# A change to a kernel

A Trainium2 kernel in Tile. Each change is traced through the code before it is run; then its result is given, and at the end why.

## The inputs

From the reference program:

~~~python
D_MODEL = 1024
BATCH = 1
SEQ = 1024
DEPTH = 2
GRID_W = 64
CTX_LEN = 256
N_EVEN = (DEPTH + 1) // 2
N_ODD = DEPTH // 2
EPS = 1e-6
ROPE_BASE = 10000.0
F32 = jnp.float32
S5_WIDTH = D_MODEL // 2
S5_GROUP = 16
S5_GROUPS = S5_WIDTH // S5_GROUP
S5_STATE = 64
MLA_HEADS = 8
MLA_NOPE = 64
MLA_ROPE = 32
MLA_V = 64
MLA_Q_RANK = D_MODEL // 4
MLA_KV_RANK = D_MODEL // 8
ATT_BLOCK = 128
EVEN_SIZES = (S5_WIDTH, MLA_Q_RANK, MLA_KV_RANK, MLA_ROPE)
EVEN_IN = sum(EVEN_SIZES)
EVEN_MIX = S5_WIDTH + MLA_HEADS * MLA_V
RET_HEADS = 4
RET_DK = 128
RET_DV = 128
RET_CHUNK = 128
RET_QK = RET_HEADS * RET_DK
RET_VW = RET_HEADS * RET_DV
RET_DECAY_OFFSETS = (0.0, 0.5)
HG_HEADS = 4
HG_DK = 128
HG_DV = 128
HG_CHUNK = 64
HG_QK = HG_HEADS * HG_DK
HG_VW = HG_HEADS * HG_DV
ODD_SIZES = (RET_QK, RET_QK, RET_VW, RET_VW, HG_QK, HG_QK, HG_QK, HG_VW, HG_VW)
ODD_IN = sum(ODD_SIZES)
ODD_MIX = RET_VW + HG_VW
D_FF = -(-8 * D_MODEL // (3 * 256)) * 256
~~~

The reference program's inputs, by name, type and shape:

~~~text
x: float32 [1, 1024, 1024]
c: float32 [1, 1024]
ctx: float32 [1, 256, 1024]
c_ctx: float32 [1024]
w_mod: float32 [2, 1024, 6144]
b_mod: float32 [2, 6144]
norm1_g: float32 [2, 1024]
norm2_g: float32 [2, 1024]
ffn_w1: float32 [2, 1024, 2816]
ffn_w3: float32 [2, 1024, 2816]
ffn_w2: float32 [2, 2816, 1024]
w_in_even: float32 [1, 1024, 928]
w_out_even: float32 [1, 1024, 1024]
s5_a_re: float32 [1, 2, 32, 64]
s5_a_im: float32 [1, 2, 32, 64]
s5_log_dt: float32 [1, 2, 32]
s5_b_re: float32 [1, 2, 32, 64, 16]
s5_b_im: float32 [1, 2, 32, 64, 16]
s5_c_re: float32 [1, 2, 32, 16, 64]
s5_c_im: float32 [1, 2, 32, 16, 64]
s5_d: float32 [1, 512]
s5_w_glu: float32 [1, 512, 512]
mla_q_norm: float32 [1, 256]
mla_w_uq: float32 [1, 256, 768]
mla_kv_norm: float32 [1, 128]
mla_w_ukv: float32 [1, 128, 1024]
w_in_odd: float32 [1, 1024, 4608]
w_out_odd: float32 [1, 1024, 1024]
ret_gn: float32 [1, 512]
hg_lb_logits: float32 [2, 512]
hg_gn: float32 [1, 512]
final_norm: float32 [1024]
~~~

## The kernel

This version passes the check below. Parts that the changes do not touch are left out, as marked.

~~~python
import itertools
import math
import types
import concourse.bass as bass
import concourse.tile as tile
from concourse import mybir
F32 = mybir.dt.float32
F32R = mybir.dt.float32r
I32 = mybir.dt.int32
AF = mybir.ActivationFunctionType
ALU = mybir.AluOpType
AX = mybir.AxisListType
PSUM = bass.MemoryType.PSUM
DRAM = bass.MemoryType.DRAM
P = 128
D = 1024
KT = D // P
CTX = 256
LAT = 1024
T = CTX + LAT
KS = 1
GROUP = 2000
DFF = 2816
NF = DFF // P
EPS = 1e-6
SEGS = ((0, 256, 1), (256, 512, 0), (768, 512, 0))
# ... lines 27 to 29 left out
NCH = T // 8
def build(tc, a):
    nc = tc.nc
    V, S, G, PE, Q = nc.vector, nc.scalar, nc.gpsimd, nc.tensor, nc.sync
    SC = 96.0 ** -0.5
    def tt(e, out, in0, in1, op):
        return e.tensor_tensor(out=out, in0=in0, in1=in1, op=op)
    def stt(out, in0, scalar, in1, op0, op1):
        return V.scalar_tensor_tensor(out=out, in0=in0, scalar=scalar, in1=in1, op0=op0, op1=op1)
    con = tc.alloc_tile_pool(name="con", bufs=1)
    big = tc.alloc_tile_pool(name="big", bufs=1)
    xpool = [None]
    def xa_tile(shape, dt, name):
        if xpool[0] is not None:
            xpool[0].release()
        xpool[0] = tc.alloc_tile_pool(name="xa_" + name, bufs=1, side="right", reuse_waits="tile")
        return xpool[0].tile(shape, dt, name=name)
    dram = tc.alloc_tile_pool(name="dram", bufs=1, space=DRAM)
    ident = con.tile([P, P], F32, name="ident")
    Q.dma_start(out=ident, in_=a["ident"])
    cols = con.tile([P, 64], F32, name="cols")
    Q.dma_start(out=cols, in_=a["cols"])
# ... lines 52 to 60 left out
    Q.dma_start(out=bmod, in_=a["bmod"])
    mod = con.tile([P, 2, 6, 2, KT], F32, name="mod")
# ... lines 63 to 68 left out
    Q.dma_start(out=cin, in_=a["cin"])
    cst = con.tile([P, KT, 32], F32, name="cst")
    V.memset(cst, 0.0)
    S.activation(out=cst[:, :, 0:2], in_=cin, func=AF.Silu)
# ... lines 73 to 76 left out
    S.activation(out=lb[:, 1:3], in_=lb[:, 1:3], func=AF.Exp)
    tt(V, lb[:, 2], lb[:, 1], lb[:, 2], ALU.add)
    V.reciprocal(out=lb[:, 2], in_=lb[:, 2])
    tt(V, lb[:, 0], lb[:, 1], lb[:, 2], ALU.mult)
    V.tensor_scalar(out=lb[:, 1], in0=lb[:, 0], scalar1=-1.0, scalar2=1.0, op0=ALU.mult, op1=ALU.add)
    def mod_done(l, part, ps, pp):
        sb = con.tile([P, 256], F32, name="modsb", tag="msb")
        S.copy(out=sb, in_=ps)
# ... lines 85 to 95 left out
        ps = []
        for k in range(KT):
            def step(split=False, k=k):
                if not ps:
                    ps.append(pp.tile([P, 256], F32, name="psmod", tag="mod", bufs=1))
                w = next(wp)
                Q.dma_start(out=w, in_=a["w_mod"][l, k * P:(k + 1) * P, part * D:part * D + D])
                def mm():
                    for j in range(4):
                        PE.matmul(ps[0][32 * j:32 * j + 32, :], cst[:, k, :], w[:, j * 256:(j + 1) * 256],
                                  start=(k == 0), stop=(k == KT - 1), tile_position=(0, 32 * j))
                    if k == KT - 1:
                        mod_done(l, part, ps[0], pp)
                if split:
                    return mm
                mm()
            yield step
    def mod_groups(l, raw, pp):
        for part in range(6):
# ... lines 115 to 132 left out
    def rsqrt(out, src, n, scale=1.0):
        v = con.tile([P, 8], F32, name="rsv", tag="rsv", bufs=2)[:, :n]
        V.tensor_scalar(out=v, in0=src, scalar1=scale, scalar2=EPS, op0=ALU.mult, op1=ALU.add)
        tt(G, out, v, nhalf[:, :n], ALU.pow)
    def rstd_col(acc, n, width, pp, tag="aux", bufs=1):
# ... lines 138 to 141 left out
        rs = con.tile([P, 4], F32, name="rs", tag="rs", bufs=3)[:, :n // P]
        rsqrt(rs, pc[:, 0:2 * (n // P):2], n // P)
        return rs
    def rstd_bc(rs, n, pp, tag="aux", bufs=1):
        pr = pp.tile([P, 512], F32, name="prow", tag=tag, bufs=bufs)
# ... lines 147 to 151 left out
    def split(e_hi, hi, lo, src):
        if e_hi is S:
            S.copy(out=hi, in_=src)
        else:
            e_hi.tensor_copy(out=hi, in_=src)
        tt(V, lo, src, hi.bitcast(F32), ALU.subtract)
    def norm_parts(x, pr, l, ps_, pa, hi, lo, wp, seg, tag="sq", bufs=3, width=512):
        t0, n, m = seg
        tms = {}
        def part(i, k):
            sh = mod[:, l, ps_, m, k:k + 1]
            h, g = hi[:, k, t0:t0 + n], lo[:, k, t0:t0 + n]
            if i == 0:
                tms[k] = wp.tile([P, width], F32, name="tm", tag=tag, bufs=bufs)[:, :n]
                stt(tms[k], x[:, k, t0:t0 + n], mod[:, l, pa, m, k:k + 1], pr, ALU.mult, ALU.mult)
                return
            tm = tms[k]
            if i == 1 and k % 2:
                S.activation(out=tm, in_=tm, func=AF.Identity, bias=sh)
                S.copy(out=h, in_=tm)
            elif i == 1:
                S.activation(out=h, in_=tm, func=AF.Identity, bias=sh)
            elif k % 2:
                tt(G, g, tm, h.bitcast(F32), ALU.subtract)
            else:
                stt(g, tm, sh, h.bitcast(F32), ALU.add, ALU.subtract)
        return part
    def norm_apply(x, pr, l, ps_, pa, hi, lo, wp, seg, tag="sq", bufs=2, width=512):
        part = norm_parts(x, pr, l, ps_, pa, hi, lo, wp, seg, tag, bufs, width)
# ... lines 181 to 187 left out
        PE.matmul(ps, wh, xh, start=start, stop=False)
        PE.matmul(ps, wh, xl, start=False, stop=False)
        PE.matmul(ps, wl, xh, start=False, stop=stop)
# ... lines 191 to 193 left out
        return V.tensor_scalar(out=out, in0=in0, scalar1=s1, scalar2=s2, op0=op0, op1=op1)
# ... lines 195 to 220 left out
        are, aim = prm[:, 0], prm[:, 1]
        dt, w1, w2, w3, mag = [new() for _ in range(5)]
# ... lines 223 to 228 left out
        k, r, r2, sn, cs = [new() for _ in range(5)]
# ... lines 230 to 252 left out
        V.reciprocal(out=den, in_=den)
# ... lines 254 to 275 left out
        V.tensor_copy(out=L12[:, 1, 1], in_=pwi[:, 8])
# ... lines 277 to 318 left out
        Q.dma_start(out=m_d[:, d, :, g0:g0 + 4].rearrange("p i g j k -> p i (g j k)"), in_=bm)
# ... lines 320 to 345 left out
        Q.dma_start(out=dk, in_=a["s5_mask"])
# ... lines 347 to 363 left out
    pp = tc.alloc_tile_pool(name="p1", bufs=1, reuse_waits="tile", space=PSUM)
    wp = tc.alloc_tile_pool(name="w1", bufs=1, reuse_waits="tile")
    prm = sa.tile([P, 3, 32], F32, name="prm")
    Q.dma_start(out=prm, in_=a["s5_a"])
# ... lines 368 to 375 left out
        t0, n, m = seg
        Q.dma_start(out=x[:, :, t0:t0 + n], in_=a["xT"][:, :, t0:t0 + n])
    early = wp.tile([P, 5120], F32, name="early", tag="early")
    ring = itertools.cycle([early[:, D * i:D * i + D] for i in range(4)])
    us = itertools.cycle([early[:, 4096 + 512 * i:4608 + 512 * i] for i in range(2)])
    def wev(src, raws=None):
        wh = wp.tile([P, KT, P], F32R, name="wh", tag="wh", bufs=3)
        wl = wp.tile([P, KT, P], F32R, name="wl", tag="wl", bufs=3)
# ... lines 384 to 386 left out
        for i, raw in enumerate(raws):
# ... lines 388 to 394 left out
    def wev_all(src, raws=None):
# ... lines 396 to 399 left out
        def __init__(self, seg):
            self.seg, self.k = seg, 0
            self.acc = xpool[0].tile([P, 512], F32, name="acc", bufs=2)
        def step(self, n):
            t0, w, m = self.seg
            for k in range(self.k, self.k + n):
                src = x[:, k, t0:t0 + w]
                if k == 0:
                    S.activation(out=self.acc[:, :w], in_=src, func=AF.Square)
                else:
                    sq = xpool[0].tile([P, 512], F32, name="sq", bufs=3)
                    S.activation(out=sq[:, :w], in_=src, func=AF.Square)
                    tt(V, self.acc[:, :w], self.acc[:, :w], sq[:, :w], ALU.add)
            self.k += n
        def col(self):
            return rstd_col(self.acc, self.seg[1], 0, pp, "pt")
    def mm_k(ps, w, seg, k):
        t0, n, m = seg
        mm3(ps, w[0][:, k, :], w[1][:, k, :], hh[:, k, t0:t0 + n], hl[:, k, t0:t0 + n], k == 0, k == KT - 1)
    def proj_mm(w, seg):
        ps = pp.tile([P, 512], F32, name="psmm", tag="mm", bufs=3)[:, :seg[1]]
# ... lines 421 to 424 left out
        t0, n, m = seg
        uS = next(us)[:, :n].rearrange("p (s n) -> p s n", s=8)
        S.copy(out=uS.rearrange("p s n -> p n s")[:, :, ::-1], in_=ps.rearrange("p (n s) -> p n s", s=8))
        Q.dma_start(out=u_d[:, i, :, t0 // 8:(t0 + n) // 8].rearrange("s c n -> c s n"), in_=uS)
# ... lines 429 to 431 left out
        for _ in range(n):
# ... lines 433 to 436 left out
        for _ in range(n):
# ... lines 438 to 441 left out
        t0, n, m = seg
# ... lines 443 to 447 left out
        rs = None
# ... lines 449 to 468 left out
        return rs, [(i, ps[i], seg) for i in range(3)]
    with tc.manual_schedule():
        load_x(SEGS[0])
        st = [Stats(seg) for seg in SEGS[:2]]
        st[0].step(8)
        m1, m0 = [list(mod_steps(0, part, ring, pp)) for part in (1, 0)]
        for step in m1[:3]:
            step()
        rs = st[0].col()
        for step in m1[3:6]:
            step()
        pr = rstd_bc(rs, CTX, pp)
        s5p = s5_powers(sa)
        next(s5p)
        for step in m1[6:]:
            step()
        for step in m0[:7]:
# ... lines 486 to 495 left out
        Q.dma_start(out=bcb[:, :, 0:512], in_=a["s5_bc"][:, 0:2].rearrange("p f g k -> p f (g k)"))
        Q.dma_start(out=bcc[:, :, 0:512], in_=a["s5_bc"][:, 2:4].rearrange("p f g k -> p f (g k)"))
# ... lines 498 to 506 left out
        rs, prev = three(w, SEGS[0], pr, [], st[1].col, after0)
        fl(2)
        st.append(Stats(SEGS[2]))
        pr = rstd_bc(rs, 512, pp)
        fm(2)
        rs, prev = three(w, SEGS[1], pr, prev, st[2].col, lambda k: st[2].step(2 if k == 0 else 1 if k < 7 else 0))
        pr = rstd_bc(rs, 512, pp)
        fm(4)
        _, prev = three(w, SEGS[2], pr, prev, None, lambda k: None)
# ... lines 516 to 529 left out
        for _ in range(n):
# ... lines 531 to 533 left out
    def raw():
        return sb.tile([P, KT, P], F32, name="wraw", tag="raw", bufs=3)
# ... lines 536 to 543 left out
        Q.dma_start(out=ug[16 * s:16 * s + 16], in_=u_d[s].rearrange("t (g k) n -> k (t g) n", k=16))
    Q.dma_start(out=ug_d, in_=ug)
    s5q(2)
    def lat_norm(seg):
        t0, n, m = seg
# ... lines 549 to 561 left out
    ws = [wev_all(a["w_even"][4 + i], [raw()]) for i in range(3)]
    for si, seg in enumerate(SEGS):
# ... lines 564 to 569 left out
    Q.dma_start(out=rope, in_=a["rope_m"])
    wkr = wp.tile([P, KT, 2, 64], F32R, name="wkr", tag="wh", bufs=3)
    rw = raw()[:, :, 0:64]
    Q.dma_start(out=rw, in_=a["w_kr"])
    split(S, wkr[:, :, 0], wkr[:, :, 1], rw)
    for (t0, n, m) in SEGS:
        ps = pp.tile([P, 512], F32, name="psmm", tag="mm", bufs=3)
# ... lines 577 to 583 left out
        S.copy(out=kt2[0:64, :n], in_=ps[64:128, :n])
# ... lines 585 to 590 left out
        S.copy(out=kt2[0:32, :n].bitcast(F32R), in_=kt1[0:32, :n])
        tt(V, kt1[0:32, :n], kt1[0:32, :n], kt2[0:32, :n], ALU.subtract)
        Q.dma_start(out=kr_d[0, :, tsl], in_=kt2[0:32, :n])
        Q.dma_start(out=kr_d[1, :, tsl], in_=kt1[0:32, :n])
# ... lines 595 to 599 left out
    for (src, th, tl) in ((a["w_uk"], ukh, ukl), (a["w_uv"], uvh, uvl)):
        rw = t512("wraw")
        Q.dma_start(out=rw, in_=src.rearrange("p h c -> p (h c)"))
# ... lines 603 to 608 left out
        Q.dma_start(out=ml[:, :gn], in_=min_d[:, d, g0:g0 + gn])
# ... lines 610 to 621 left out
    for j, (t0, n, m) in enumerate(SEGS):
# ... lines 623 to 628 left out
    Q.dma_start(out=wq, in_=a["w_uqr"])
# ... lines 630 to 632 left out
        for (t0, n, m) in SEGS:
# ... lines 634 to 662 left out
    def attention(wp, pp):
# ... lines 664 to 672 left out
        wx = [wp.tile([P, D], F32R, name=f"wx{i}") for i in range(4)]
# ... lines 674 to 722 left out
            B.st = wp.tile([P, 4, 4], F32, name="st", bufs=3)
# ... lines 724 to 774 left out
            of = wp.tile([P, 512], F32, name="of", bufs=2)
# ... lines 776 to 841 left out
            pr = pp.tile([P, 512], F32, name="pr", tag="S", bufs=4)[:, :P]
# ... lines 843 to 850 left out
        def y_gelu(i):
            yg.append(wp.tile([P, T], F32, name="yg", tag="pt", bufs=8))
            S.activation(out=yg[i].rearrange("p (n t) -> p t n", t=8), in_=ys[i], func=AF.Gelu_apprx_tanh)
        def y_split(i):
            tag, n = (("kb", 4), ("pt", 8))[i // 2]
            yh.append(wp.tile([P, T], F32R, name="yh", tag=tag, bufs=n))
            yl.append(wp.tile([P, T], F32R, name="yl", tag=tag, bufs=n))
            V.tensor_copy(out=yh[i], in_=yg[i])
            tt(G if i % 2 else V, yl[i], yg[i], yh[i].bitcast(F32), ALU.subtract)
        last = [[(m_unit, 15, "S", 4), (y_load, 2), (y_load, 3), (o_load, 0, 1, 2)], [(r_unit, 3, 4), (y_gelu, 0)],
# ... lines 861 to 866 left out
        slots = [(None, [(q_unit, 0, 1)])]
# ... lines 868 to 888 left out
        slots = slots[::-1]
        n = 0
        while slots or cq or px or pc or pd:
# ... lines 892 to 896 left out
            pair = cq.pop(0) if cq and (n > 5) else None
# ... lines 898 to 946 left out
        return yg, yh, yl, wx, [wp.tile([P, w], F32, name=n, bufs=2)[:, :512] for n, w in (("of", 512), ("mo", 576))]
# ... lines 948 to 955 left out
    flat = []
    with tc.manual_schedule():
        yg, yh, yl, wx, sgs = attention(wp, pp)
# ... lines 959 to 965 left out
    xpool[0] = tc.alloc_tile_pool(name="nrm", bufs=1, side="right", reuse_waits="tile")
# ... lines 967 to 974 left out
    for i in range(4):
# ... lines 976 to 980 left out
        raw = wp.tile([P, 4, P], F32, name="wgr", tag="t2k", bufs=6)
        Q.dma_start(out=raw, in_=a["w_glu"][i])
        wh = wp.tile([P, 4, P], F32R, name="wgh", tag="t2k", bufs=6)
        wl = wp.tile([P, 4, P], F32R, name="wgl", tag="t2k", bufs=6)
# ... lines 985 to 995 left out
    pre = []
    for t0, n, m in HSEGS[0]:
        pre.append(pp.tile([P, 512], F32, name="pso", tag="S", bufs=4))
# ... lines 999 to 1003 left out
    def wunit(src, rp=None):
        raw = rp.tile([P, KT, P], F32, name="fraw", bufs=4) if rp else ww.tile([P, KT, P], F32, name="wraw", tag="wr", bufs=2)
        Q.dma_start(out=raw, in_=src)
        wh = ww.tile([P, KT, P], F32R, name="wh", tag="wh", bufs=2)
        wl = ww.tile([P, KT, P], F32R, name="wl", tag="wl", bufs=2)
# ... lines 1009 to 1013 left out
    class Acc:
        def __init__(self, pool, segs, pre=""):
            self.acc = [pool.tile([P, n], F32, name=f"acc{pre}{i}") for i, (t0, n, m) in enumerate(segs)]
            self.segs, self.rs = segs, [None] * len(segs)
        def add(self, i, xd, d, pool, e=G):
            t0, n, m = self.segs[i]
            src, acc = xd[:, t0:t0 + n], self.acc[i]
            if d == 0:
                S.activation(out=acc, in_=src, func=AF.Square)
            else:
                sq = pool.tile([P, XW], F32, name="sq", tag="pu", bufs=PUB)[:, :n]
                S.activation(out=sq, in_=src, func=AF.Square)
                tt(e, acc, acc, sq, ALU.add)
        def col(self, i, pp):
            self.rs[i] = rstd_col(self.acc[i], self.segs[i][1], 0, pp)
        def bc(self, i, pp):
            return rstd_bc(self.rs[i], self.segs[i][1], pp)
    MIXK = (4, 5, 6, 7, 0, 1, 2, 3)
    def out_proj(l, x, load, w, hi, lo, segs, acc, pool, pp, order, pre=(), late=None, rp=None, save=None):
        ws = [None] * len(pre)
        for d in range(KT):
            done = d < len(pre)
            while len(ws) < min(d + 2, KT):
                ws.append(wunit(w[len(ws)], rp if len(ws) > len(pre) + 1 else None))
            if not done:
                wh, wl = ws[d]
# ... lines 1040 to 1054 left out
    def prep(l, ps_, pa, x, acc, segs, save, pp):
        for i, (t0, n, m) in enumerate(segs):
# ... lines 1057 to 1059 left out
            pr = acc.bc(i, pp)
# ... lines 1061 to 1066 left out
    def combos(x, nh, ops, xs):
        b11, b12 = x[:, 0:4, 0:nh], x[:, 0:4, nh:2 * nh]
        b21, b22 = x[:, 4:8, 0:nh], x[:, 4:8, nh:2 * nh]
# ... lines 1070 to 1090 left out
    class Ffn:
        def __init__(self, l, nh, segs, ops, ring, pool, rpool, pp, fill=lambda raw: iter(())):
            self.l, self.nh, self.segs, self.ops, self.ring, self.pool, self.pp = l, nh, segs, ops, ring, pool, pp
            self.pend, self.rpool, self.tpool = None, rpool, pool
            self.fill = fill(self.raw)
            self.pre = [self.raws("ffn_w1", 0), self.raws("ffn_w3", 0)]
# ... lines 1097 to 1101 left out
        def raw(self, src):
            r = self.rpool.tile([P, KT, P], F32, name="fraw", bufs=4)
            Q.dma_start(out=r if len(src.shape) == 3 else r.rearrange("p k c -> p (k c)"), in_=src)
            return r
        def raws(self, n, j):
            return [self.raw(a[n][self.l, 2 * j + i]) for i in range(2)]
        def wset(self, n, j):
            r1, r2 = self.pre.pop(0) if self.pre else self.raws(n, j)
            a11, a12, a21, a22 = r1[:, 0:4], r1[:, 4:8], r2[:, 0:4], r2[:, 4:8]
            s = [self.pool.tile([P, 4, P], F32, name="fsum", bufs=2) for _ in range(2)]
            w = [self.wsplit(a11)]
            tt(G, s[0], a21, a22, ALU.add)
            w.append(self.wsplit(s[0]))
            tt(G, s[1], s[0], a11, ALU.subtract)
            w.append(self.wsplit(s[1]))
            tt(G, s[0], a12, s[1], ALU.subtract)
            w.append(self.wsplit(s[0]))
            tt(G, a21, a11, a21, ALU.subtract)
            w.append(self.wsplit(a21))
            w.append(self.wsplit(a12))
            w.append(self.wsplit(a22))
            return w
        def ps(self):
            return self.pp.tile([P, 512], F32, name="psf", tag="p", bufs=6)
        def tmp(self):
            return self.tpool.tile([P, XW], F32, name="pu", tag="pu", bufs=PUB)[:, :self.nh]
        def seven(self, w, o, done, order=range(7)):
            nh = self.nh
            A, B, C = [self.ps()[:, :nh] for _ in range(3)]
            def prod(ps, i, start):
                (wh, wl), (xh, xl) = w[i], self.ops[i]
                for k in range(4):
                    mm = [(wh, xh), (wh, xl), (wl, xh)]
                    for j, (u, v) in enumerate(mm):
                        PE.matmul(ps, u[:, k], v[:, k], start=start and k == 0 and j == 0, stop=(k == 3 and j == 2),
                                  skip_group_check=True)
            p1, p5, u2, u3 = [self.tmp() for _ in range(4)]
            def step(i):
                if i == 0:
                    prod(A, 0, True)
                    S.copy(out=p1, in_=A)
                elif i == 1:
                    prod(C, 1, True)
                    S.copy(out=p5, in_=C)
                elif i == 2:
                    prod(B, 2, True)
                    tt(V, u2, p1, B, ALU.add)
                elif i == 3:
                    prod(C, 3, False)
                    tt(V, o[0], u2, C, ALU.add)
                    done(1, o[0])
                elif i == 4:
                    prod(B, 4, False)
                    tt(V, u3, p1, B, ALU.add)
                    tt(G, o[2], u3, p5, ALU.add)
                    done(3, o[2])
                elif i == 5:
                    prod(A, 5, False)
                    done(0, A)
                else:
                    prod(B, 6, False)
                    tt(V, o[1], p1, B, ALU.add)
                    done(2, o[1])
            for i in order:
                step(i)
        def pair(self, j):
            nh = self.nh
            s = self.pool.tile([P, 4, nh], F32, name="s")
            c = self.pool.tile([P, 3, nh], F32, name="c")
            g = [self.pool.tile([P, 4, nh], F32R, name=n) for n in ("gh", "gl")]
            self.seven(self.wset("ffn_w1", j), [s[:, i] for i in (1, 2, 3)],
                       lambda i, v: S.activation(out=s[:, i], in_=v, func=AF.Silu))
            self.w2()
            if 0 < j < NF // 2 - 1:
                next(self.fill, None)
            def gate(i, v):
                tt(G if i and j < NF // 2 - 1 else V, s[:, i], s[:, i], v, ALU.mult)
                split(S, g[0][:, i], g[1][:, i], s[:, i])
            self.seven(self.wset("ffn_w3", j), [c[:, i] for i in range(3)], gate)
            g = [v.rearrange("p (f t) n -> p f (t n)", f=2) for v in g]
            self.pend = j, g
        def w2_load(self):
            j, g = self.pend
            r = [self.raw(a["ffn_w2"][self.l, (2 * j + i) * P:(2 * j + i + 1) * P]) for i in range(2)]
            return [[self.wsplit(r[i][:, 4 * h:4 * h + 4]) for i in range(2)] for h in range(2)]
        def w2_units(self, w, units):
            g, x = self.pend[1], self.x
            ps = [self.ps() for _ in units]
            for f in range(2):
                for u, (i, d) in enumerate(units):
                    t0, n, m = self.p_segs[i]
                    wh, wl = w[d // 4][f]
                    mm3(ps[u][:, :n], wh[:, d % 4], wl[:, d % 4], g[0][:, f, t0:t0 + n], g[1][:, f, t0:t0 + n],
                        f == 0, f == 1)
            for u, (i, d) in enumerate(units):
                t0, n, m = self.p_segs[i]
                xd = x[:, d, t0:t0 + n]
                stt(xd, ps[u][:, :n], mod[:, self.l, 5, m, d:d + 1], xd, ALU.mult, ALU.add)
        def w2(self, first=4):
            if self.pend:
                w = self.w2_load()
                us = [(i, d) for d in range(KT) for i in range(len(self.p_segs))]
                self.w2_units(w, us[:first])
                for u in us[first:]:
                    self.w2_units(w, [u])
            self.pend = None
        def run(self, p, x, mid):
            self.x, self.p_segs = x, self.segs[p]
# ... lines 1210 to 1215 stand in the diff
    def stats(acc, segs, x, pool):
        for d in range(0, KT, 2):
            for d in (d, d + 1):
                for i in range(len(segs)):
                    acc.add(i, x[:, d], d, pool)
            yield
    def mix2(*v):
        return [x for y in zip(*v) for x in y]
    XW, PUB = 384, 5
    x_d = dram.tile([P, KT, T], F32, name="x_d")
    xs_d = dram.tile([2, P, KT, HALF[0]], F32, name="xs_d")
    x = two(HALF[0], 2)
    wf = tc.alloc_tile_pool(name="w5", bufs=1, reuse_waits="tile")
    pp = tc.alloc_tile_pool(name="p5", bufs=1, reuse_waits="tile", space=PSUM)
    opx = wf.tile([P, 7680], F32R, name="opx")
    accs = [Acc(xpool[0], HSEGS[0])]
    fr = tc.alloc_tile_pool(name="fr", bufs=1, side="right", reuse_waits="tile")
    for _ in range(4):
        fr.tile([P, KT, P], F32, name="fraw", bufs=4)
    v = slots([(opx, 0, 7680), (flat[0], 0, 5120), (flat[1], 0, 5120)], 1280, 14)
    ops = [[v[2 * i + j].rearrange("p (k t) -> p k t", k=4) for j in range(2)] for i in range(7)]
    rs = mix2(*[slots([(f, 5120, 10240)], 1024, 5) for f in flat])
    ww = tc.alloc_tile_pool(name="ww", bufs=1, reuse_waits="tile")
    for p in range(2):
        if p:
            accs.append(Acc(xpool[0], HSEGS[p]))
# ... lines 1242 to 1247 left out
        out_proj(0, x[p], load, a["w_oe"], mh[p], ml[p], HSEGS[p], accs[p], ww, pp, OK, () if p else [pre])
        if p == 0:
            for _ in itertools.chain(prep(0, 3, 4, x[0], accs[0], HSEGS[0], xs_d[0], pp), combos(x[0], 320, ops, xs_d[0])):
# ... lines 1251 to 1253 left out
    f = Ffn(0, 320, HSEGS, ops, itertools.cycle(rs), wp, fr, pp,
            lambda raw: mod_groups(1, raw, pp))
    cb = combos(x[1], 320, ops, xs_d[1])
    f.run(0, x[0], itertools.chain([0], prep(0, 3, 4, x[1], accs[1], HSEGS[1], xs_d[1], pp), itertools.islice(cb, 1)))
    next(cb)
    f.w2()
    acc = Acc(xpool[0], HSEGS[0])
    f.run(1, x[1], itertools.chain(stats(acc, HSEGS[0], x[0], wp),
                                   prep(1, 0, 1, x[0], acc, HSEGS[0], x_d[:, :, 0:HALF[0]], pp)))
    hh, hl = halves(HALF[0])
    f.ring = iter(rs[6:])
    w2 = f.w2_load()
    for k in range(KT):
        S.copy(out=hh[0][:, k], in_=x[0][:, k])
        tt(G if k % 2 else V, hl[0][:, k], x[0][:, k], hh[0][:, k].bitcast(F32), ALU.subtract)
    acc = Acc(xpool[0], HSEGS[1])
    with tc.manual_schedule(engines={PE.engine}):
        for i, d in itertools.product(range(2), range(KT)):
            if i or d > 3:
                f.w2_units(w2, [(i, d)])
            elif d == 0:
                f.w2_units(w2, [(0, j) for j in range(4)])
            acc.add(i, x[1][:, d], d, wp, V if i else G)
            if i == 1 and d == 4:
                acc.col(0, pp)
        pr = acc.bc(0, pp)
    norm_apply(x[1], pr, 1, 0, 1, hh[1], hl[1], wp, HSEGS[1][0], "pu", PUB, XW)
# ... lines 1281 to 1285 left out
    ww = tc.alloc_tile_pool(name="ww", bufs=1, reuse_waits="tile")
    with tc.tile_pool(name="w6b", bufs=1, reuse_waits="tile") as wp, tc.tile_pool(name="p6b", bufs=2, reuse_waits="tile", space=PSUM) as pp:
# ... lines 1288 to 1298 left out
        def ev_copy(dst):
            return lambda ps, t0, n: S.copy(out=dst[:, t0 - CTX:t0 - CTX + n], in_=ps)
        def ev_silu(dst):
            return lambda ps, t0, n: S.activation(out=dst[:, t0 - CTX:t0 - CTX + n], in_=ps, func=AF.Silu)
        qr = wp.tile([P, LAT], F32, name="qr", bufs=2)
        sg = wp.tile([P, LAT], F32, name="sg", bufs=2)
        first = [(wunit(a["w_odd"][16]), ev_copy(qr)), (wunit(a["w_odd"][32]), ev_silu(sg))]
# ... lines 1306 to 1356 left out
        def tail(c0, on, gn, sg, tile_i, mix=None):
# ... lines 1358 to 1461 left out
        for h in range(4):
            def ev_rope(dst, sc):
                def ev(ps, t0, n):
# ... lines 1465 to 1469 left out
                    r2 = wp.tile([P, 512], F32, name="r2")
# ... lines 1471 to 1483 left out
            for d in range(2):
                tt(G if d else V, qs[:, d], qT.rearrange("p (c t) -> p c t", c=8),
# ... lines 1486 to 1496 left out
            if h == 3:
                flat = [big.tile([P, KT * T], F32R, name="mix", tag=t) for t in ("H1", "H0")]
# ... lines 1499 to 1501 left out
                pre = [pp.tile([P, 512], F32, name="pso", tag="mm", bufs=2) for _ in range(2)]
                def oproj(d, ks):
                    for k in ks:
                        mm3(pre[d], wo[d][0][:, k], wo[d][1][:, k], mh[0][:, k], ml[0][:, k],
                            k == MIXK[0], k == MIXK[-1])
                todo = list(MIXK[:-1])
                def hook():
                    ready = iter(todo[:])
                    for no, ns in ((0, 0), (0, 2), (1, 2), (1, 1), (1, 1), (1, 1)):
                        for _ in range(no):
                            k = todo.pop(0)
                            for d in range(2):
                                oproj(d, [k])
                        for k in itertools.islice(ready, ns):
                            mix_split(0, k)
                        yield
            def ret_po(c0):
# ... lines 1519 to 1532 left out
                for c in range(4):
                    V.tensor_scalar(out=on[:, c], in0=po[:, c], scalar1=mv[:, c, 0:1], scalar2=rr[:, c:c + 1],
                                    op0=ALU.subtract, op1=ALU.mult)
                return on
            if h < 3:
                for c0 in (0, 4):
                    tail(c0, ret_po(c0), retg[:, h:h + 1], sg, h)
                continue
            with tc.manual_schedule(engines={PE.engine}):
# ... lines 1542 to 1544 left out
                tail(0, on[0], retg[:, h:h + 1], sg, h, mix)
# ... lines 1546 to 1548 left out
                tail(4, on[1], retg[:, h:h + 1], sg, h, mix)
    XW, PUB = 512, 5
    LH = ((0, 512, 0),)
    xpool[0].release()
    hold = tc.alloc_tile_pool(name="hold", bufs=1, side="right", reuse_waits="tile")
    opx = hold.tile([P, 8192], F32R, name="opx")
    for _ in range(4):
        hold.tile([P, KT, P], F32, name="fraw", bufs=4)
    xpool[0] = tc.alloc_tile_pool(name="x8", bufs=1, side="right", reuse_waits="tile")
    x = [xpool[0].tile([P, KT, 512], F32, name=f"x{i}") for i in range(2)]
    wp = tc.alloc_tile_pool(name="w8", bufs=1, reuse_waits="tile")
    pp = tc.alloc_tile_pool(name="p8", bufs=1, reuse_waits="tile", space=PSUM)
    for tag in ("room", "aux"):
        pp.tile([P, 512], F32, name="room", tag=tag)
    part = lambda t, i: t[:, 2048 * i:2048 * i + 2048]
    pairs = [(part(opx, 0), part(opx, 1)), (part(flat[0], 0), part(flat[1], 0)), (part(flat[0], 1), part(flat[1], 1)),
             (part(flat[0], 4), part(flat[1], 4)), (part(flat[0], 2), part(flat[1], 2)), (part(opx, 2), part(opx, 3)),
             (part(flat[0], 3), part(flat[1], 3))]
    ops = [[v.rearrange("p (k t) -> p k t", k=4) for v in hl_] for hl_ in pairs]
    def mix_b():
        mix_load(1)
        for k in MIXK[:-1]:
            mix_split(1, k)
    kk = [slice(0, 2), slice(2, 4)]
    def cut(i, src):
        for k in kk:
            split(S, ops[i][0][:, k], ops[i][1][:, k], src[:, k])
# ... lines 1576 to 1607 stand in the diff
    cut(3, b22)
    sub(b12, b21, b12)
    cut(4, b11)
# ... lines 1611 to 1631 stand in the diff
    for t in range(2):
# ... lines 1633 to 1683 stand in the diff
            if k > 4:
                tt(G, xk, xk, prs, ALU.mult)
                S.activation(out=xk, in_=xk, func=AF.Copy, scale=fng[:, k:k + 1])
            else:
# ... lines 1688 to 1729 stand in the diff
    hold.release()
    finish(con, big, dram)
def finish(*pools):
    for p in reversed(pools):
        p.release()
def _rope(dim):
    import numpy as np
    rows = LAT // 64
    r, col = np.meshgrid(np.arange(rows, dtype=np.float32), np.arange(64, dtype=np.float32), indexing="ij")
    quarter = dim // 4
    inv = np.float32(10000.0) ** (-np.arange(quarter, dtype=np.float32) / np.float32(quarter))
    ang = np.concatenate([r.reshape(-1, 1) * inv, col.reshape(-1, 1) * inv], axis=-1).astype(np.float32)
    return np.cos(ang).T.astype(np.float32), np.sin(ang).T.astype(np.float32)
def _constants():
    import numpy as np
    f = np.float32
    c = {"ident": np.eye(P, dtype=f)}
    co, si = _rope(32)
    tab = np.zeros((P, 2, LAT), f)
    cc = np.repeat(co, 2, axis=0)
    ss = np.repeat(si, 2, axis=0)
    ss[0::2] *= -1
    tab[:, 0] = np.tile(cc, (4, 1))
    tab[:, 1] = np.tile(ss, (4, 1))
    c["rope_m"] = tab
    co, si = _rope(128)
    c["rope_r"] = np.ascontiguousarray(np.stack([np.concatenate([co, co]), np.concatenate([si, -si])], 1))
# ... lines 1757 to 1779 left out
def _lay(inp):
# ... lines 1781 to 1784 left out
    def units(w, M=P):
        K, N = w.shape
# ... lines 1787 to 1803 left out
    wr = np.stack([wq[..., 64:], wq[..., 64 + sw]], 3).reshape(2, P, 2, 4, 2, 32)
    o["w_uqr"] = wr.transpose(1, 2, 4, 0, 3, 5).reshape(P, 4, 2, P)
# ... lines 1806 to 1811 left out
    for n in ("ffn_w1", "ffn_w3"):
        o[n] = np.stack([units(w) for w in g[n]])
    o["ffn_w2"] = g["ffn_w2"]
# ... lines 1815 to 1842 left out
~~~

## The check

Each version is built for the chip and then run in the instruction-level simulator with its race detector on. The run must end, and the outputs must be finite and agree with the reference within bounds. A version can fail by a data race, a semaphore race, a deadlock, NaN or inf, wrong values, a read of memory that it has not written, or a refusal by the build. The simulator fills memory that was never written with NaN and refuses most reads of bytes that still belong to an earlier tile. Tile gives a tile its slot at its first write; tiles of one tag take their slots in the order in which the code first writes them, while other ready work may be reordered; a deadlock over slots is found when the kernel is built.

## Change 1, to the kernel above

~~~diff
--- before.py
+++ after.py
@@ -1210,6 +1210,167 @@
             for j in range(NF // 2):
                 self.pair(j)
                 next(mid, None)
+    class WSet:
+        def __init__(self, f, n, j):
+            self.f, self.s = f, []
+            self.r = f.pre.pop(0) if f.pre else [f.raw(a[n][f.l, 2 * j + i]) for i in range(2)]
+            self.w = {}
+        def get(self, i):
+            if i not in self.w:
+                r1, r2 = self.r
+                a11, a12, a21, a22 = r1[:, 0:4], r1[:, 4:8], r2[:, 0:4], r2[:, 4:8]
+                if i == 1:
+                    src = self.f.fsum()
+                    tt(G, src, a21, a22, ALU.add)
+                    self.s.append(src)
+                elif i == 2:
+                    src = self.f.fsum()
+                    tt(G, src, self.s[0], a11, ALU.subtract)
+                    self.s.append(src)
+                elif i == 3:
+                    src = self.s[0]
+                    tt(G, src, a12, self.s[1], ALU.subtract)
+                elif i == 4:
+                    src = a21
+                    tt(G, src, a11, a21, ALU.subtract)
+                else:
+                    src = {0: a11, 5: a12, 6: a22}[i]
+                o = next(self.f.ring)
+                o = [o[:, 512 * i:512 * i + 512].rearrange("p (k c) -> p k c", c=P) for i in range(2)]
+                split(S, o[0], o[1], src)
+                self.w[i] = o
+            return self.w[i]
+    class Gate:
+        def __init__(self, l, nh, ops, ring, raw):
+            self.l, self.nh, self.ops, self.ring, self.rawt = l, nh, ops, ring, raw
+            self.pre = []
+            self.pre = [[self.raw(a[n][l, i]) for i in range(2)] for n in ("ffn_w1", "ffn_w3")]
+        def pools(self, spool, tpool, pp):
+            self.spool, self.tpool, self.pp = spool, tpool, pp
+        def raw(self, src):
+            r = self.rawt()
+            Q.dma_start(out=r if len(src.shape) == 3 else r.rearrange("p k c -> p (k c)"), in_=src)
+            return r
+        def fsum(self):
+            return self.spool.tile([P, 4, P], F32, name="fsum", bufs=2)
+        def wset(self, n, j):
+            return WSet(self, n, j)
+        def seven(self, w, o, done):
+            nh, st = self.nh, {}
+            def ps(n):
+                if n not in st:
+                    st[n] = self.pp.tile([P, 512], F32, name="psf", tag="p", bufs=6)[:, :nh]
+                return st[n]
+            def tmp(n):
+                st[n] = self.spool.tile([P, nh], F32, name="pu", bufs=3)
+                return st[n]
+            def prod(n, i, start):
+                (wh, wl), (xh, xl) = w.get(i), self.ops[i]
+                for k in range(4):
+                    for j, (u, v) in enumerate([(wh, xh), (wh, xl), (wl, xh)]):
+                        PE.matmul(ps(n), u[:, k], v[:, k], start=start and k == 0 and j == 0, stop=(k == 3 and j == 2),
+                                  skip_group_check=True)
+                return st[n]
+            def step(i):
+                if i == 0:
+                    v = prod("A", 0, True)
+                    S.copy(out=tmp("p1"), in_=v)
+                elif i == 1:
+                    v = prod("C", 1, True)
+                    S.copy(out=tmp("p5"), in_=v)
+                elif i == 2:
+                    tt(V, o[0], st["p1"], prod("B", 2, True), ALU.add)
+                elif i == 3:
+                    tt(V, o[0], o[0], prod("C", 3, False), ALU.add)
+                    done(1, o[0])
+                elif i == 4:
+                    tt(V, o[2], st["p1"], prod("B", 4, False), ALU.add)
+                    tt(G, o[2], o[2], st["p5"], ALU.add)
+                    done(3, o[2])
+                elif i == 5:
+                    done(0, prod("A", 5, False))
+                else:
+                    tt(V, o[1], st["p1"], prod("B", 6, False), ALU.add)
+                    done(2, o[1])
+            return step
+        def pair(self, j, store, head=None, mid=None):
+            nh, have = self.nh, set()
+            s = self.spool.tile([P, 4, nh], F32, name="s", bufs=1)
+            b11, b12, b21, b22 = [s[:, n] for n in range(4)]
+            c = []
+            def gate(i, v):
+                tt(V, s[:, i], s[:, i], v, ALU.mult)
+                have.add(i)
+                if i == 3:
+                    store(3, b22)
+                if i in (1, 3) and {1, 3} <= have:
+                    tt(G, c[3], b22, b12, ALU.subtract)
+                    store(4, c[3])
+                if i == 0:
+                    store(0, b11)
+                if i < 2 or i == 3:
+                    if {0, 1, 3} <= have:
+                        tt(G, b12, b12, b11, ALU.subtract)
+                        store(1, b12)
+                        tt(G, c[4], c[3], b11, ALU.add)
+                        store(2, c[4])
+                else:
+                    store(5, b21)
+                    tt(G, c[3], b21, c[4], ALU.subtract)
+                    store(6, c[3])
+            def silu(i, v):
+                S.activation(out=s[:, i], in_=v, func=AF.Silu)
+            args = ([s[:, i] for i in (1, 2, 3)], silu), (c, gate)
+            st = [self.seven(w, *v) for w, v in zip(head, args)] if head else []
+            for t in st:
+                t(0)
+                t(5)
+            if head:
+                yield
+            ct = self.tpool.tile([P, 5, nh], F32, name="c")
+            c.extend(ct[:, i] for i in range(5))
+            for n, v in zip(("ffn_w1", "ffn_w3"), args):
+                w = None if head else self.wset(n, j)
+                t = st.pop(0) if head else self.seven(w, *v)
+                for i in range(0 if head else 7):
+                    w.get(i)
+                for i in (1, 2, 3, 4, 6) if head else range(7):
+                    t(i)
+                if mid and n == "ffn_w1":
+                    mid()
+            yield
+    W2_ORDER = (0, 5, 1, 3, 2, 4, 6)
+    def w2_op(l, i, j, raw, fsum, slot, t_d):
+        wh, wl = slot[:, 0:512], slot[:, 512:1024]
+        w = a["ffn_w2"][l, 2 * j * P:(2 * j + 2) * P].rearrange("(f p) c -> p f c", p=P)
+        if i == 2:
+            Q.dma_start(out=wl.bitcast(F32), in_=t_d[1, j])
+            split(S, wh, wl, wl.bitcast(F32))
+            return wh, wl
+        r = raw().rearrange("p (f k) c -> p f (k c)", f=2)
+        if i in (0, 5, 6):
+            q, c = {0: (0, 0), 5: (1, 0), 6: (1, 512)}[i]
+            Q.dma_start(out=r[:, 0], in_=w[:, q, c:c + 512])
+            src = r[:, 0]
+        elif i == 1:
+            src = fsum()
+            Q.dma_start(out=r, in_=w[:, :, 512:])
+            tt(G, src, r[:, 0], r[:, 1], ALU.add)
+            Q.dma_start(out=t_d[0, j], in_=src)
+        elif i == 4:
+            src = fsum()
+            Q.dma_start(out=r.rearrange("p f c -> p (f c)"), in_=w[:, 0])
+            tt(G, src, r[:, 0], r[:, 1], ALU.subtract)
+        else:
+            src, s = raw().rearrange("p (f k) c -> p f (k c)", f=2)[:, 0], fsum()
+            Q.dma_start(out=r[:, 1], in_=t_d[0, j])
+            Q.dma_start(out=r[:, 0], in_=w[:, 0, 0:512])
+            Q.dma_start(out=src, in_=w[:, 1, 0:512])
+            tt(G, s, r[:, 1], r[:, 0], ALU.subtract)
+            Q.dma_start(out=t_d[1, j], in_=s)
+            tt(G, src, src, s, ALU.subtract)
+        split(S, wh, wl, src)
+        return wh, wl
     def slots(parts, n, c):
         v = [t[:, i:i + n] for t, t0, t1 in parts for i in range(t0, t1 - n + 1, n)]
         return v[:c]
@@ -1576,32 +1737,48 @@
     def sub(out, in0, in1):
         for e, k in zip((V, G), kk):
             tt(e, out[:, k], in0[:, k], in1[:, k], ALU.subtract)
-    def normed(p, acc):
-        acc.col(0, pp)
-        pr = acc.bc(0, pp)
-        for k in range(KT):
+    def normed(p, pr, ks):
+        for k in ks:
             h = x[p][:, k]
             stt(h, h, mod[:, 1, 4, 0, k:k + 1], pr, ALU.mult, ALU.mult)
             S.activation(out=h, in_=h, func=AF.Identity, bias=mod[:, 1, 3, 0, k:k + 1])
     b11, b12, b21, b22 = x[0][:, 0:4], x[1][:, 0:4], x[0][:, 4:8], x[1][:, 4:8]
+    g_d = dram.tile([7, NF // 2, P, 512], F32, name="g_d")
+    fraw = lambda: hold.tile([P, KT, P], F32, name="fraw", bufs=4)
+    slots8 = []
+    first = [part(flat[i], 4)[:, c:c + 1024] for i in range(2) for c in (0, 1024)]
+    f = Gate(1, 512, ops, itertools.chain(first, (v for v in iter(lambda: next(slots8[0]), None))), fraw)
     for p in range(2):
         acc = Acc(hold, LH)
         out_proj(1, x[p], lambda d: Q.dma_start(out=x[p][:, d], in_=x_d[:, d, 512 * p:512 * p + 512]),
                  a["w_oo"], mh[p], ml[p], LH, acc, wp, pp, MIXK, () if p else [[v] for v in pre], None if p else mix_b, hold,
                  lambda d: Q.dma_start(out=xs_d[p, :, d, 0:512], in_=x[p][:, d]))
         if p == 0:
-            normed(0, acc)
+            acc.col(0, pp)
+            normed(0, acc.bc(0, pp), range(KT))
             cut(0, b11)
             cut(5, b21)
+    w1, w3 = [f.wset(n, 0) for n in ("ffn_w1", "ffn_w3")]
+    for w in (w1, w3):
+        for i in (0, 5):
+            w.get(i)
     wp.release()
     ww.release()
     wr = tc.alloc_tile_pool(name="wr8", bufs=1, reuse_waits="tile")
-    ring = wr.tile([P, 8192], F32R, name="ring")
-    for _ in range(2):
-        wr.tile([P, 4, P], F32, name="fsum", bufs=2)
-    normed(1, acc)
+    ring = [wr.tile([P, 1024], F32R, name=f"ring{i}") for i in range(4)]
+    for n, w, b in (("fsum", 512, 2), ("s", 2048, 1), ("pu", 512, 3)):
+        for _ in range(b):
+            wr.tile([P, w], F32, name=n, bufs=b)
+    f.pools(wr, None, pp)
+    store = lambda j: lambda i, v: Q.dma_start(out=g_d[i, j], in_=v)
+    pair0 = f.pair(0, store(0), (w1, w3))
+    next(pair0)
+    acc.col(0, pp)
+    pr = acc.bc(0, pp)
+    normed(1, pr, range(4))
     sub(b12, b12, b11)
     cut(1, b12)
+    normed(1, pr, range(4, KT))
     sub(b12, b22, b12)
     cut(2, b12)
     sub(b11, b12, b11)
@@ -1611,21 +1788,14 @@
     cut(6, b12)
     xpool[0].release()
     f8 = tc.alloc_tile_pool(name="f8", bufs=1, side="right", reuse_waits="tile")
-    ring2 = f8.tile([P, 2048], F32R, name="ring2")
-    g_d = dram.tile([NF // 2, P, 4, 512], F32, name="g_d")
-    f = Ffn(1, 512, None, ops, itertools.cycle(slots([(ring, 0, 8192), (ring2, 0, 2048)], 1024, 10)), wr, hold, pp)
+    ring2 = [f8.tile([P, 1024], F32R, name=f"ring2{i}") for i in range(5)]
+    slots8.append(itertools.cycle(ring + ring2))
     f.tpool = f8
-    for j in range(NF // 2):
-        s = f8.tile([P, 4, 512], F32, name="s")
-        c = f8.tile([P, 3, 512], F32, name="c")
-        f.seven(f.wset("ffn_w1", j), [s[:, i] for i in (1, 2, 3)],
-                lambda i, v: S.activation(out=s[:, i], in_=v, func=AF.Silu), (0, 5, 1, 2, 3, 4, 6) if j == 0 else range(7))
-        def gate(i, v):
-            tt(V, s[:, i], s[:, i], v, ALU.mult)
-            if i in (0, 2):
-                Q.dma_start(out=g_d[j, :, i:i + 2], in_=s[:, i:i + 2])
-        f.seven(f.wset("ffn_w3", j), [c[:, i] for i in range(3)], gate)
+    next(pair0)
+    for j in range(1, NF // 2):
+        next(f.pair(j, store(j)))
     f8.release()
+    slots8[0] = itertools.cycle(ring + [v[:, c:c + 1024] for v in pairs[6] for c in (0, 1024)])
     pp.release()
     xb = tc.alloc_tile_pool(name="xb", bufs=1, side="right", reuse_waits="tile")
     xo = xb.tile([P, KT, LAT], F32, name="xo")
@@ -1633,51 +1803,37 @@
         Q.dma_start(out=xo[:, :, 512 * t:512 * t + 512], in_=xs_d[t, :, :, 0:512])
     pp = tc.alloc_tile_pool(name="p9", bufs=1, reuse_waits="tile", space=PSUM)
     bank = lambda: pp.tile([P, 512], F32, name="pso", tag="o", bufs=8)
-    wslots = itertools.cycle([part(ring, i) for i in (2, 3, 0)])
-    gslots = itertools.cycle([v for hl_ in pairs for v in hl_] + [part(ring, 1)])
-    NG = 15
-    held = {}
-    def g_load(fi):
-        r = f.raw(g_d[fi // 2, :, 2 * (fi % 2):2 * (fi % 2) + 2])
-        v = next(gslots)
-        h, l = v[:, 0:1024], v[:, 1024:2048]
-        split(S, h, l, r.rearrange("p k c -> p (k c)"))
-        held[fi] = h, l
-    def w_load(f0, grp):
-        r = hold.tile([P, KT, P], F32, name="fraw", bufs=4).rearrange("p k c -> p (k c)").rearrange("p (f c) -> p f c", f=2)
-        Q.dma_start(out=r, in_=a["ffn_w2"][1, f0 * P:(f0 + 2) * P, 512 * grp:512 * grp + 512].rearrange("(f p) c -> p f c", p=P))
-        v = next(wslots)
-        wh, wl = [v[:, 1024 * i:1024 * i + 1024].rearrange("p (f c) -> p f c", f=2) for i in range(2)]
-        split(S, wh, wl, r)
-        return wh, wl
-    def mms(ps, w, fi, d, t0, n, first, last):
-        wh, wl = [v[:, fi % 2, P * d:P * d + P] for v in w]
-        h, l = [v[:, t0:t0 + n] for v in held[fi]]
-        c = t0 % 512
-        o = ps[:, c:c + n]
+    xslots = itertools.cycle([v[:, c:c + 1024] for hl_ in pairs[:6] for v in hl_ for c in (0, 1024)])
+    fsum = lambda: wr.tile([P, 4, P], F32, name="fsum", bufs=2).rearrange("p k c -> p (k c)")
+    def x_op(i, j):
+        v = next(xslots)
+        h, l = v[:, 0:512], v[:, 512:1024]
+        Q.dma_start(out=l.bitcast(F32), in_=g_d[i, j])
+        split(S, h, l, l.bitcast(F32))
+        return h, l
+    def mms(o, w, xx, b, t0, n, first, last):
+        (wh, wl), (h, l) = [v[:, P * b:P * b + P] for v in w], [v[:, t0:t0 + n] for v in xx]
         PE.matmul(o, wh, h, start=first, stop=False, skip_group_check=True)
         PE.matmul(o, wh, l, start=False, stop=False, skip_group_check=True)
         PE.matmul(o, wl, h, start=False, stop=last, skip_group_check=True)
     accs = [hold.tile([P, 512], F32, name=n) for n in ("acc0", "sum1")]
-    SEG = ((0, 512), (512, 256), (768, 256))
-    def out_add(ps, d, si, e):
-        t0, n = SEG[si]
+    def put(o, d, t0, n):
         xk = xo[:, d, t0:t0 + n]
-        stt(xk, ps[:, t0 % 512:t0 % 512 + n], mod[:, 1, 5, 0, d:d + 1], xk, ALU.mult, ALU.add)
+        stt(xk, o, mod[:, 1, 5, 0, d:d + 1], xk, ALU.mult, ALU.add)
+    def stat(d, t0, n, e=G):
+        xk = xo[:, d, t0:t0 + n]
         acc = accs[t0 // 512][:, t0 % 512:t0 % 512 + n]
         if d == 0:
             S.activation(out=acc, in_=xk, func=AF.Square)
         else:
-            sq = wr.tile([P, 4, P], F32, name="fsum", bufs=2).rearrange("p k c -> p (k c)")[:, :n]
+            sq = fsum()[:, :n]
             S.activation(out=sq, in_=xk, func=AF.Square)
             tt(e, acc, acc, sq, ALU.add)
-    def col(si):
-        t0, n = SEG[si]
+    def col(t0, n):
         return rstd_col(accs[t0 // 512][:, t0 % 512:t0 % 512 + n], n, 0, pp, "o", 8)
-    def scale(si, rs):
-        t0, n = SEG[si]
+    def scale(t0, n, rs):
         pr = rstd_bc(rs, n, pp, "o", 8)
-        prs = wr.tile([P, 4, P], F32, name="fsum", bufs=2).rearrange("p k c -> p (k c)")[:, :n]
+        prs = fsum()[:, :n]
         S.copy(out=prs, in_=pr)
         for k in (5, 0, 6, 1, 7, 2, 3, 4):
             xk = xo[:, k, t0:t0 + n]
@@ -1688,42 +1844,40 @@
                 stt(xk, xk, fng[:, k:k + 1], pr, ALU.mult, ALU.mult)
         for k in range(0, KT, 2):
             Q.dma_start(out=a["out"][:, k:k + 2, t0:t0 + n], in_=xo[:, k:k + 2, t0:t0 + n])
-    order1 = list(range(NF))
-    order2 = list(range(NF - NG + 1, NF)) + list(range(NF - NG + 1))
+    NJ, NT = NF // 2, 3
+    t_d = dram.tile([2, NJ, P, 512], F32, name="t_d")
+    DEST = {0: (1, 2, 3), 5: (0,), 1: (3,), 3: (1,), 2: (1,), 4: (3,), 6: (2,)}
+    DONE = {5: (0, 0), 2: (0, 512), 4: (4, 512)}
     with tc.manual_schedule(engines={PE.engine}):
-        ps = [bank() for _ in range(8)]
-        for n_, fi in enumerate(order1):
-            if fi % 2 == 0:
-                w = w_load(fi, 0)
-            g_load(fi)
-            for b in range(8):
-                mms(ps[b], w, fi, b % 4, 512 * (b // 4), 512, n_ == 0, n_ == NF - 1)
-        for b in range(8):
-            for si in ((0,) if b < 4 else (1, 2)):
-                out_add(ps[b], b % 4, si, G)
-        ps = [bank() for _ in range(8)]
-        tail = order2[-4:]
-        ws = {}
-        for n_, fi in enumerate(order2):
-            if fi % 2 == 0:
-                ws[fi] = ws[fi + 1] = w_load(fi, 1)
-            if fi <= NF - NG:
-                g_load(fi)
-            if fi in tail:
-                continue
-            for b in range(8):
-                mms(ps[b], ws[fi], fi, b % 4, 512 * (b // 4), 512, n_ == 0, False)
-        rs = None
-        for si, (t0, n) in enumerate(SEG):
-            for d in range(4):
-                for fi in tail:
-                    mms(ps[d + 4 * (t0 // 512)], ws[fi], fi, d, t0, n, False, fi == tail[-1])
-                out_add(ps[d + 4 * (t0 // 512)], 4 + d, si, V if si == 2 else G)
-                if si and d == 1:
-                    rs = col(si - 1)
-                if si and d == 3:
-                    scale(si - 1, rs)
-        scale(2, col(2))
+        for i in W2_ORDER:
+            if i in (0, 1, 2):
+                ps = [bank() for _ in range(4)]
+            new, end = i in (0, 1, 2), i in (5, 3, 6)
+            wx = [None] * NJ
+            for j in range(NJ):
+                wx[j] = w2_op(1, i, j, fraw, fsum, next(slots8[0]), t_d), x_op(i, j)
+                if j < NJ - NT:
+                    for b in range(4):
+                        mms(ps[b], *wx[j], b, 0, 512, new and j == 0, False)
+                if i == 6 and j == 1:
+                    rs = col(512, 512)
+                if i == 6 and j == 3:
+                    scale(512, 512, rs)
+            for t0, n in ((0, 256), (256, 256)) if i == 6 else ((0, 512),):
+                for b in range(4):
+                    for j in range(NJ - NT, NJ):
+                        mms(ps[b][:, t0:t0 + n], *wx[j], b, t0, n, False, end and j == NJ - 1)
+                    for u in DEST[i]:
+                        put(ps[b][:, t0:t0 + n], 4 * (u // 2) + b, 512 * (u % 2) + t0, n)
+                    if i in DONE:
+                        stat(DONE[i][0] + b, DONE[i][1], 512)
+                    if i == 6:
+                        stat(4 + b, t0, n, V if t0 else G)
+                        if t0 and b == 1:
+                            rs = col(0, 256)
+                        if t0 and b == 3:
+                            scale(0, 256, rs)
+        scale(256, 256, col(256, 256))
     pp.release()
     xb.release()
     wr.release()
~~~

### Trace

1. Hunk by hunk.
   - Hunk 1 adds `WSet`, `Gate` (its `raw`, `fsum`, `seven`, `pair`), `W2_ORDER` and `w2_op`. Tags touched: `fsum`, `pu`, `s`, `c`, `p`, and whatever `rawt` supplies.
   - Hunk 2 makes `normed` take `pr, ks`, adds `g_d` [7, 11, P, 512], and defines `fraw` over `hold`. It builds `f = Gate(...)` before the two `out_proj` calls. It fills w1/w3 items 0 and 5 before `wp.release()`, replaces `ring` by four 1024-wide tiles, and runs the first half of `pair0`.
   - Hunk 3 makes `ring2` five tiles, feeds `slots8`, and runs pairs 0 to 10 through `f.pair`.
   - Hunk 4 replaces the w2 loops by a seven-product loop with `xslots`, `x_op`, `w2_op`, `t_d`, and reshapes `put`, `stat`, `col`, `scale`.

2. Product operands in `WSet.get`. For i = 1, `s[0] = a21 + a22`; for i = 2, `s[1] = s[0] - a11`; for i = 3, `s[0] = a12 - s[1]`; for i = 4, `a21 = a11 - a21` in place. The orders used are 0..6, or 0, 5 and then 1, 2, 3, 4, 6. Item 1 reads `a21` before item 4 overwrites it in both. The values match the old `wset`.

3. Gated operands. With c3 = b22 - b12, T1 = b12 - b11, c4 = c3 + b11 and b21 - c4, does `gate` ever read `c[3]` before it is written? On pair 0, `t(5)` of the second product calls `gate(0)`, with `have` = {0}; `c` is still empty and no branch indexes it. Later step 3 gives `gate(1)`, have {0, 1}; step 4 gives `gate(3)`, which writes `c[3]` first and then meets `{0, 1, 3} <= have`. Step 6 gives `gate(2)` last. No index error and no early read.

4. Temporaries of `pair0`. `pu` has 3 buffers: p1 of w1, p1 of w3, then p5 of w1; p5 of w3 follows the release of w1's pair. PSUM tag "p" has 6 banks and the head holds two A banks. The first half suffices with what it holds.

5. Raw tiles of `Gate`. Constructor: `self.pre = [[self.raw(a[n][l, i]) for i in range(2)] for n in ("ffn_w1", "ffn_w3")]`. That is 2 × 2 = 4 calls of `fraw()`, each `hold.tile([P, KT, P], F32, name="fraw", bufs=4)`, each followed at once by `Q.dma_start(out=r ...)`. The earlier reservation loop `for _ in range(4): hold.tile(..., name="fraw", bufs=4)` writes nothing, so it holds no slot. After the constructor all four `fraw` slots of `hold` are taken by first writes.

6. Does anything in `out_proj` ask `hold` for `fraw`? The call still passes `hold` as the fourteenth argument, which is `rp`. Inside: `ws.append(wunit(w[len(ws)], rp if len(ws) > len(pre) + 1 else None))`, and `wunit` does `rp.tile([P, KT, P], F32, name="fraw", bufs=4) if rp`.
   - p = 0: `pre` has 2 entries, so `ws` starts at length 2. At d = 2, lengths 2 and 3 are not above 3, so the tag "wr" serves. At d = 3, length 4 > 3, so `fraw` from `hold` is requested. The same holds for lengths 5, 6, 7.
   - p = 1: `pre` is (), so lengths 2 to 7 take `fraw`.
   So there are 4 + 6 further tiles under the same tag, written after Gate's four in code order. Could the tags differ because the variables differ (`r`, `raw`)? The unassigned reservation loop and the `x{i}`, `acc{i}` names show the name serving as tag, so they are one tag.

7. When is the first Gate tile released? A tile is released after all its accessors. The four tiles are w1.r1, w1.r2, w3.r1, w3.r2.
   - Before `wp.release()` only `w.get(i)` for i in (0, 5) runs, reading `a11` and `a12` of r1.
   - `a11` is read again by `get(2)` and `get(4)`, `a12` by `get(3)`, and `a21`, `a22` by `get(1)`, `get(4)`, `get(6)`. These occur in the second `next(pair0)`, after `f8` is opened.
   - So no Gate tile is free before the splits of the second half of `pair0`.

8. Can that second half be pulled ahead of `out_proj`? w1.r1 is freed soonest, after `get(4)`. `get(1)` writes `self.f.fsum()` in `wr`, and its split writes the next item of `f.ring`; `first` had four items, spent on w1/w3 items 0 and 5, so the next are `ring[0..3]`, tiles of `wr`. `wr` is opened after `wp.release()` and `ww.release()`. The 34 KiB of `wr` start where `ww` stood, opened before w8 on the same side; `ww` holds wh, wl and wr buffers. Those are written and read by `wunit` and by the matmuls of `out_proj` through p = 1, d = 7. A first write there waits for the `ww` tiles' last users. Even disregarding that, w1.r2 and the w3 tiles reach ring2 in `f8`, opened on the right after `x8` is released, whose x tiles are outputs of both `out_proj` calls.

9. The cycle, closed. The DMA filling `fraw` for unit 4 of p = 0 waits for a Gate tile's release. That release waits for `get(4)` of w1. `get(4)` needs `get(1)`, `get(2)` and the `wr` ring writes. Those wait for the `ww` tiles used by `out_proj` p = 1, which writes after, and takes `fraw` slots behind, unit 4 of p = 0. Reordering does not help: the tag's first-write order puts Gate's four tiles first. Before the change, the `Ffn` with its `pre` loads stood after both `out_proj` calls and after `normed`, so these four loads queued behind the projection's raws.

10. Remaining places.
    - `first` lies in `part(flat[i], 4)`, which is `pairs[3]`; `cut(3, b22)` writes it after the head matmuls in code, a tracked write after read.
    - In the last loop `xslots` has 6 × 2 × 2 = 24 slots and `slots8[0]` 4 + 4 = 8, with at most 3 deferred j; `xslots` excludes `pairs[6]`.
    - `t_d[0]` is written by i = 1 and read by i = 3; `t_d[1]` is written by i = 3 and read by i = 2. `W2_ORDER` is 0, 5, 1, 3, 2, 4, 6, so each is written before it is read.
    - Every new PSUM access is by PE, V or S; the GpSimd operands `c`, `s`, `fsum` and `pu` are SBUF.
    - The mix loads of `mix_b` are left out, and nothing rests on them.

11. Weighing. One fault stands out: four early weight loads pin every `fraw` slot while `out_proj` still needs that tag. It holds on every schedule and would be met at build, before any value is produced. The arithmetic, the DRAM orders and the engine choices traced give no earlier fault. The forecast is a slot deadlock found by the builder.

Verdict before the run: it deadlocks (chance of passing: 6 in 100).

### Result

The version deadlocked.

~~~text
DeadlockException: Deadlock detected!
Tile fraw_24170 (needed by I-24171, InstDMACopy from kernel.py::1006) is waiting for a slot of tag 'fraw' (without tag= or offset=, a tile's tag is its name) of pool 'hold' (bufs=4); all of that tag's slots are held by fraw_24087, fraw_24089, fraw_24091, fraw_24093.
If the tiles on a line above must be live at the same time, raise bufs= for their tag or give some of them another tag.
  line 1992, in kernel: with tile.TileContext(nc, schedule_with_timeline_sim=True) as tc:
~~~

## Trying a fix

Step 9 found this cycle. The message's holders fraw_24087, fraw_24089, fraw_24091 and fraw_24093 are the four constructor loads of `Gate`; fraw_24170, filled by I-24171 at line 1006 in `wunit`, is the projection raw queued behind them. The construction must follow both `out_proj` calls.

~~~diff
--- before.py
+++ after.py
@@ -1748,5 +1748,4 @@
     slots8 = []
     first = [part(flat[i], 4)[:, c:c + 1024] for i in range(2) for c in (0, 1024)]
-    f = Gate(1, 512, ops, itertools.chain(first, (v for v in iter(lambda: next(slots8[0]), None))), fraw)
     for p in range(2):
         acc = Acc(hold, LH)
@@ -1759,4 +1758,5 @@
             cut(0, b11)
             cut(5, b21)
+    f = Gate(1, 512, ops, itertools.chain(first, (v for v in iter(lambda: next(slots8[0]), None))), fraw)
     w1, w3 = [f.wset(n, 0) for n in ("ffn_w1", "ffn_w3")]
     for w in (w1, w3):
~~~

All ten projection raws now come before the four `Gate` raws in tag order, and each is released after its split in `wunit`. Items 0 and 5 still go to `first` before `wp.release()`, and the early half of `pair0` stays. No tile is added, so the space total is unchanged. The remaining risk is a second fault in the seven-product tail or in the pool handover, which the build never got as far as judging. Chance of passing: 84 in 100.

The patched version passed the check.

The run confirms the order: with `Gate` built after both `out_proj` calls, the check passes; the patched version was not run on a chip. The patch cures the fault and gives up loading the first four raws ahead of the projections' own; they can now be loaded only as the last projection raws leave their slots. "The construction must follow both" is too strong: deferring only the raw loads would do. The forecast's "after its split in `wunit`" rests partly on left-out lines.

## Why change 1 failed

The deciding rule is that of the code and the build: tiles of one tag are first written in code order, and each keeps its slot until its last accessor. A prefetch may therefore fill a tag only if the tile whose slot each later request takes has no accessor that waits on that request. The kernel before the change kept to this by building `Ffn`, with its `pre` loads, after both `out_proj` calls.

On a chip. The build stops while the instructions are being ordered, so no program exists and nothing reaches a chip.

The trace in hindsight. The forecast was right, and steps 5 to 9 reached the cause. The passing run of the patched version, in which only the place of the constructor differs, bears it out.

Step 6 is false in "At d = 2, lengths 2 and 3 are not above 3": length 2 is added at d = 1, and length 3 at d = 2. Its totals, 4 + 6, stand.

Step 9 overstates in "`get(4)` needs `get(1)`, `get(2)`": `get(4)` reads `a11` and `a21` and overwrites `a21` in place, so it waits for `get(1)`'s read of `a21` but takes no value from `get(2)`. The release of w1.r1 does wait for `get(2)`, which reads `a11`, so the cycle stands.

Step 1 is false in "Hunk 4 replaces the w2 loops by a seven-product loop": the diff has five hunks, and that loop is in the fifth.

The result settles the doubt over the tag, since it prints that "a tile's tag is its name". Step 8 rested in part on left-out lines: the splits in `wunit` (1009 to 1013) and the matmuls in `out_proj` (1040 to 1054) are not printed. The failing run tested none of step 10's accesses; the patched version ran with them and passed.

To carry over. When a change adds a prefetch into a fixed-size tag or moves one earlier, count its first writes against `bufs` and list every later request for that tag that comes before the prefetched tiles' last readers. Then check whether those readers depend on the code that makes the requests.
